# A change to a kernel

A Trainium2 kernel in raw Bass. Each change is traced through the code before it is run; then its result is given, and at the end why.

## The inputs

From the reference program:

~~~python
D_MODEL = 1024
BATCH = 1
SEQ = 256
DEPTH = 2
N_MIXERS = 2
PLE_DIM = 256
FFN_HIDDEN = ((8 * D_MODEL // 3 + 255) // 256) * 256
DA_HEADS = 8
DA_HEAD_DIM = D_MODEL // (2 * DA_HEADS)
Q_BLOCK = 128
NA_HEADS = 16
NA_HEAD_DIM = D_MODEL // NA_HEADS
GRID_W = 64
NA_KR = 8
NA_KC = 16
NORM_EPS = 1e-6
SUBLN_EPS = 1e-5
DEPTH_2 = 1
N_META = 16
D_MIX = D_MODEL
HEAD_DIM = 64
D_ATTN = D_MIX // 2
N_ATTN_HEADS = D_ATTN // HEAD_DIM
D_CONV = D_MIX - D_ATTN
N_CONV_GROUPS = D_CONV // HEAD_DIM
CONV_WIDTH = 3
D_FF = 4 * D_MODEL
EPS = 1e-5
NEG_INF = -1e30
D_IN_PROJ = 3 * D_ATTN + N_ATTN_HEADS + 3 * D_CONV
_drawn_inputs = setup_inputs
def setup_inputs(seed=0):
    out = dict(first_inputs(seed))
    for name, value in second_inputs(seed + 1).items():
        if name != "x":
            out[name + "_2"] = value
    return out
def setup_inputs(seed=0):
    import zlib
    import numpy as np
    out = dict(_drawn_inputs(seed))
    spreads = {}
    factors = {'norm_ple': 4.416,
     'da_lambda_k1': 8.0,
     'da_lambda_q2': 8.0,
     'out_norm_g_2': 3.834,
     'norm_mlp_g_2': 3.586,
     'final_norm_g_2': 2.697}
    for name, (base, spread) in spreads.items():
        noise = np.random.default_rng([zlib.crc32(name.encode()), seed]).standard_normal(out[name].shape)
        drawn = base * np.exp(spread * noise) if base else spread * noise
        out[name] = __import__('jax').numpy.asarray(drawn.astype(out[name].dtype))
    for name, factor in factors.items():
        out[name] = (out[name] * factor).astype(out[name].dtype)
    return out
~~~

## The kernel

This version passes the check below. Parts that the changes do not touch are left out, as marked.

~~~python
import math
from contextlib import ExitStack
import concourse.bass as bass
from concourse import mybir
ALU = mybir.AluOpType
ACT = mybir.ActivationFunctionType
F32 = mybir.dt.float32
F32R = mybir.dt.float32r
I32 = mybir.dt.int32
AX_X = mybir.AxisListType.X
P = 128
D = 1024
S = 256
TB = S // P
META = 16
T = META + S
KD = D // P
X0 = 64
XP = X0 + S
UNIT = 2048
RAW = 4
RING = 4
# ... lines 23 to 34 left out
class Order:
    def __init__(self, sem, keys):
        self.sem = sem
        self.place = {k: n + 1 for n, k in enumerate(keys)}
        assert len(self.place) == len(keys)
    def nth(self, *key):
        return self.place[key]
def two_blocks_kernel(nc, t, out):
    ctx = ExitStack()
    with ctx:
        def sb(name, shape, dt=F32):
            return ctx.enter_context(nc.sbuf_tensor(name, shape, dt))
        def sem(name):
            return ctx.enter_context(nc.semaphore(name))
# ... lines 49 to 62 left out
        PARTS = [("q", 0), ("k", 0), ("v", 0), ("k", 1), ("v", 1), ("q", 2), ("k", 2), ("v", 2), ("q", 3), ("k", 3), ("v", 3)]
# ... lines 64 to 98 left out
        for kh in range(2):
# ... lines 100 to 112 left out
        raw = sb("raw", [P, RAW, UNIT])
        wh = sb("wh", [P, RING, UNIT], F32R)
        wl = sb("wl", [P, RING, UNIT], F32R)
        h = sb("h", [P, TB, D])
        hn = sb("hn", [P, TB, D])
        xh = sb("xh", [P, KD, XP], F32R)
        xl = sb("xl", [P, KD, XP], F32R)
# ... lines 120 to 130 left out
        ident = sb("ident", [P, P])
# ... lines 132 to 148 left out
        gain_cols = sb("gain_cols", [P, KD])
# ... lines 150 to 158 left out
        bank = [ctx.enter_context(nc.psum_tensor(f"bank{i}", [P, 512], F32)) for i in range(8)]
# ... lines 160 to 201 left out
        def tok(b):
            return slice(X0 + b * P, X0 + (b + 1) * P)
        NORMS = ["mix0", "ffn0", "ple0", "mix1", "ffn1", "ple1", "fin1", "mix2", "ffn2", "fin2"]
        BC = [(b, c) for b in range(2) for c in range(2)]
        CB = [(b, c) for c in range(2) for b in range(2)]
        TURNS = []
        for l in range(3):
            TURNS += [(f"mix{l}", *k) for k in CB] + ([("meta", 0, 0)] if l == 0 else [])
            TURNS += [(f"att{l}", b, c) for c in range(2) for b in range(2)]
            TURNS += [(f"ffn{l}", *k) for k in CB]
            if l < 2:
                TURNS += [(f"ple{l}", *k) for k in CB]
        SQ, NRM = [], []
        for n in NORMS:
            if n == "fin1":
                SQ += [(m, b, c) for c in range(2) for m in ("fin1", "mix2") for b in range(2)]
                NRM += [(m, b, c) for c in range(2) for b in range(2) for m in ("fin1", "mix2")]
            elif n != "mix2":
                SQ += [(n, *k) for k in (BC if n == "mix0" else CB)]
                NRM += [(n, *k) for k in (CB if n in LATER else BC)] if n != "mix0" else []
            if n == "mix0":
                SQ.append(("meta", 0, 0))
                NRM.append(("meta", 0, 0))
        ATT = [(l, i) for l in range(3) for i in range(16)]
        ITS = [(l, j, b) for l in range(3) for j in range(ffn_shape[l][0]) for b in range(2)]
        s_raw = [sem(f"raw_landed{i}") for i in range(RAW)]
        s_hi = sem("unit_hi")
        s_lo = sem("unit_lo")
        s_used = sem("unit_used")
        sumsq = Order(sem("sumsq"), SQ)
# ... lines 232 to 239 stand in the diff
        diag_ready = Order(sem("diag_ready"), [("mix0",), ("mix1",), ("mix2",)])
        r_spread = Order(sem("r_spread"), [("mix0",), ("mix1",), ("mix2",)])
        r_ready = Order(sem("r_ready"), [("mix0",), ("mix1",), ("mix2",)])
        k_ready = Order(sem("k_ready"), QUARTERS + [(2, 0), (2, 1)])
        v_ready = Order(sem("v_ready"), QUARTERS + [(2, c) for c in range(3)])
        scored = Order(sem("scored"), ATT)
        shifted = Order(sem("shifted"), ATT)
        exped = Order(sem("exped"), ATT)
        mixed = Order(sem("mixed"), [(0, i) for i in range(16)])
        p_turned = Order(sem("p_turned"), ATT)
        p_copied = Order(sem("p_copied"), ATT)
        valued = Order(sem("valued"), ATT)
        o_out0 = Order(sem("o_out0"), [(0, g) for g in range(4)])
        o_out = Order(sem("o_out"), [(1, g) for g in range(4)] + [(2, g) for g in range(2)])
        head_sq = Order(sem("head_sq"), [(0, 0), (0, 1), (0, 2), (0, 3), (2, 0), (2, 1)])
        heads = Order(sem("heads"), [(0, c, b) for c in range(2) for b in range(2)] + [(2, 0), (2, 1)])
        emb_turned = Order(sem("emb_turned"), [(l,) for l in range(2)])
        emb_hi = Order(sem("emb_hi"), [(l,) for l in range(2)])
        emb_lo = Order(sem("emb_lo"), [(l,) for l in range(2)])
        pp_done = Order(sem("pp_done"), [(l,) for l in range(2)])
        pp_ready = Order(sem("pp_ready"), [(l, b) for l in range(2) for b in range(2)])
# ... lines 261 to 264 left out
        summed = Order(sem("summed"), SUMS)
        gate_e = Order(sem("gate_e"), [(l, n, b) for l in range(2) for n in range(2) for b in range(2)])
# ... lines 267 to 270 left out
        added = Order(sem("added"), RES)
        up_done = Order(sem("up_done"), [(l, j) for l in range(3) for j in range(ffn_shape[l][0])])
        act_e = Order(sem("act_e"), ITS)
        act_a = Order(sem("act_a"), ITS)
        a_turned = Order(sem("a_turned"), ITS)
        a_hi = Order(sem("a_hi"), ITS)
        a_lo = Order(sem("a_lo"), ITS)
# ... lines 278 to 281 left out
        s_x = [sem(f"x_landed{b}") for b in range(TB)]
        s_gain = [sem(f"gain_landed{i}") for i in range(2)]
        s_first = [sem(f"first_unit_landed{k}") for k in range(4)]
        s_gain_first = sem("gain_first_landed")
        s_gturned = sem("gain_first_turned")
        s_gcols = sem("gain_cols_ready")
# ... lines 288 to 308 left out
        s_rkeys = sem("r_keys_ready")
        s_qcopied = sem("q_copied")
        s_kcopied = sem("k_copied")
        s_cdone = sem("c_blocks_done")
        s_udone = sem("u_blocks_done")
        s_bdone = sem("b_first_half_done")
        s_c = sem("c_over_rms")
        s_cu = sem("cu_ready")
        s_y = sem("y_ready")
        s_ysq = sem("y_squared")
        s_ysum = sem("y_squares_summed")
        s_yroot = sem("y_roots_ready")
        s_yspread = sem("y_roots_spread")
        s_ynormed = sem("y_normed")
        s_residual = sem("residual_normed")
        s_store = sem("stored")
        def used(eng, u):
            eng.wait_ge(s_used, u + 1)
        def wait(eng, order, *key):
            eng.wait_ge(order.sem, order.nth(*key))
        def split_count(u):
            return 4 * (u + 1) if u < 2 else u + 7
        def turn_bank(name, b, c):
            if (name, c) == ("mix0", 1):
                return bank[4 + b]
            if name in ("att0", "att1") and c == 0:
                return bank[b]
            return bank[6 + b]
        def up_bank(j, b):
            return bank[2 * b] if j == 0 else bank[4 + b]
        def pp_bank(b, n):
            return bank[4 + n] if b == 0 else bank[2 * n]
        SLOTS = 12
        STEPS = [[]] + [[s] for s in range(8)] + [[], [8], [9], [10], [11], [], [], [12], [13]]
        TAIL = 14
        def part_of_slot(slot):
            return PARTS[2 + slot // 2]
        def part_bank(part, c):
            return bank[(PARTS.index((part, c)) + 1) % 4]
        GROUP = (4, 4, 8)
        STEPS_2 = [[], [0], [1, 2]] + [[2 * n - 3, 2 * n - 2] for n in range(3, 11)] + [[]] * 4
        PROB_2 = (0, 256, 640, 896)
        def prob_2(s, n):
            flat = prob[:, :, :].rearrange("p a b -> p (a b)")
# ... lines 353 to 355 left out
        def head_rows(half):
            return slice(64 * half, 64 * half + 64)
# ... lines 358 to 361 left out
        def _(sp):
            for b in range(TB):
                sp.dma_start(h[:, b, :], t["x"][0].rearrange("(b p) n -> p b n", p=P)[:, b, :]).then_inc(s_x[b], 16)
            for i in range(NU):
                if i >= RAW:
                    sp.wait_ge(s_lo, split_count(i - RAW))
                dst = raw[:, i % RAW, :]
                dst = dst.rearrange("p (k n) -> p k n", n=units[i][-1][1])
                if i == 0:
                    for k in range(4):
                        sp.dma_start(dst[:, k, :], units[0][0][2][:, k, :]).then_inc(s_first[k], 16)
                    continue
                for c0, c1, src in units[i]:
                    sp.dma_start(dst[:, :, c0:c1], src).then_inc(s_raw[i % RAW], 16)
# ... lines 376 to 379 left out
        landed = []
        count = [0] * RAW
        for i in range(NU):
            count[i % RAW] += 16 * len(units[i]) if i else 0
            landed.append(count[i % RAW])
        @block.gpsimd
        def _(pool):
# ... lines 387 to 398 left out
            link(nc.gpsimd.memset(ident[:, :], 0.0))
            nc.gpsimd.affine_select(out=ident[:, :], in_=ident[:, :], compare_op=ALU.not_equal, fill=1.0, base=0,
# ... lines 401 to 407 left out
            pool.wait_ge(s_raw[1], landed[1])
# ... lines 409 to 412 left out
            with nc.allow_non_contiguous_dma("biases and convolution weights, a few KB"):
# ... lines 414 to 418 left out
                for at in (0, 64):
                    pool.dma_start(bf[at:at + 8, :], t["b_f_2"].rearrange("a h -> h a")).then_inc(s_small, 16)
# ... lines 421 to 456 left out
            wait(pool, turned, "mix1", 1, 1)
# ... lines 458 to 500 left out
        def _(act):
            own = [0]
            split = [0]
# ... lines 504 to 507 left out
            def split_to(n):
                while split[0] < min(n, NU):
                    i = split[0]
                    act.wait_ge(s_raw[i % RAW], landed[i])
                    if i >= RING:
                        used(act, i - RING)
                    nc.scalar.activation(wh[:, i % RING, :], raw[:, i % RAW, :], ACT.Copy).then_inc(s_hi, 1)
                    split[0] += 1
            def square(name, b, c, junk, src=h):
                i = 4 * NORMS.index(name) + 2 * b + c
                nc.scalar.activation(junk, src[:, b, 512 * c:512 * c + 512], ACT.Square, scale=D ** -0.5,
                                     accum_out=stat[:, i:i + 1]).then_inc(sumsq.sem, 1)
            def squares_and_turns(stage, name, c):
                for b in range(TB):
                    i = 2 * c + b
                    wait(act, added, stage, c, b)
                    square(name, b, c, prob[:, i, :] if i < 3 else pt[:, 0, :])
                    turn_hi(name, b, c)
            def turn_hi(name, b, c):
                wait(act, turned, name, b, c)
                nc.scalar.activation(xh[:, 4 * c:4 * c + 4, tok(b)],
                                     turn_bank(name, b, c)[:, :].rearrange("p (k s) -> p k s", k=4),
                                     ACT.Copy).then_inc(turned_hi.sem, 1)
# ... lines 531 to 561 stand in the diff
                    square("mix0", b, c, hn[:, b, 512 * c:512 * c + 512])
            act.wait_ge(s_meta, 32)
            nc.scalar.activation(meta_n, meta_s, ACT.Square, scale=D ** -0.5,
                                 accum_out=stat[0:META, 40:41]).then_inc(sumsq.sem, 1)
            split_to(4)
            wait(act, turned, "meta", 0, 0)
            nc.scalar.activation(xh[:, :, X0 - META:X0], bank[6][:, 0:P].rearrange("p (k s) -> p k s", k=KD),
                                 ACT.Copy).then_inc(turned_hi.sem, 1)
            act.wait_ge(s_lamr, 1)
            nc.scalar.activation(lam[:, 2:4], lam[:, 0:2], ACT.Exp).then_inc(s_lamr, 1)
            def exponentials(l, s):
                if s >= 16:
                    return
                g, b = s // 2, s % 2
                wait(act, shifted, l, s)
                if l < 2:
                    for m in range(2):
                        ins = nc.scalar.activation(prob[:, s % 3, 256 * m:256 * m + 256], prob[:, s % 3, 256 * m:256 * m + 256],
                                                   ACT.Exp, scale=-1.0, bias=row_neg[:, s % 3, m:m + 1],
                                                   accum_out=row_sum[:, b, 2 * g + m:2 * g + m + 1])
                    ins.then_inc(exped.sem, 1)
                else:
                    n = META + P * (b + 1)
                    nc.scalar.activation(prob_2(s, n), prob_2(s, n), ACT.Exp, scale=-1.0,
                                         bias=row_neg[:, s % 4, 0:1],
                                         accum_out=row_sum[:, b, g:g + 1]).then_inc(exped.sem, 1)
            def copy_turned(l, i):
# ... lines 589 to 594 left out
                nc.scalar.activation(pt[:, i % 2, 0:n], bank[6][:, 0:n], ACT.Copy).then_inc(p_copied.sem, 1)
            def attention_step(l, s):
# ... lines 597 to 603 left out
                if l == 0 and 0 <= e < 16 and e % 4 == 3:
                    g = e // 4
                    wait(act, valued, 0, e)
                    nc.scalar.activation(hn[:, :, 256 * g:256 * g + 256],
                                         bank[7][:, :].rearrange("p (b n) -> p b n", b=TB), ACT.Copy).then_inc(o_out0.sem, 1)
# ... lines 609 to 613 left out
                    for b in range(TB):
                        for m in range(2):
                            at, col = P * (2 * b + m), 4 * b + 2 * (g % 2) + m
                            ins = nc.scalar.activation(p_in[:, at:at + P], hn[:, b, P * (2 * g + m):P * (2 * g + m + 1)],
                                                       ACT.Square, accum_out=hst_m[:, 8 * (g // 2) + col:8 * (g // 2) + col + 1])
                    ins.then_inc(head_sq.sem, 1)
            def spread_root(name, src):
                wait(act, r_spread, name)
                nc.scalar.activation(r_cols[:, META:T], src[:, 0:S], ACT.Copy).then_inc(r_ready.sem, 1)
            def feed_forward(l):
                n_it, kt, dn = ffn_shape[l]
                name = f"ffn{l}"
                for j in range(n_it):
# ... lines 627 to 631 left out
                    for b in range(TB):
# ... lines 633 to 638 left out
                        if l < 2:
                            ins = nc.scalar.activation(e_s[:, b, 0:256], up_bank(j, b)[:, 0:256], ACT.Tanh,
                                                       scale=r_half[:, LATER.index(name), b:b + 1])
# ... lines 642 to 645 left out
                    for b in range(TB):
                        wait(act, a_turned, l, j, b)
                        nc.scalar.activation(ah[:, 0:256 * kt].rearrange("p (k s) -> p k s", s=S)[:, :, b * P:(b + 1) * P],
                                             bank[6 + b][:, 0:kt * P].rearrange("p (k s) -> p k s", s=P),
                                             ACT.Copy).then_inc(a_hi.sem, 1)
                split_to(first["down", l, n_it - 1] + dn + 3)
            for l in range(LAYERS):
                def q_out(c):
# ... lines 654 to 656 left out
                    for m in range(2 * c, 2 * c + (4 if c == 0 else 2)):
                        ins = nc.scalar.activation(q_t[:, m, :], q_t[:, m, :], ACT.Identity, scale=HEAD_SCALE,
                                                   bias=bias_q8[:, m:m + 1])
                    ins.then_inc(q_ready.sem, 1)
                def v_copy(c):
                    used(act, first["v", 0, c])
                    cols = slice(256 * c, 256 * c + 256)
                    for b in range(TB):
                        ins = nc.scalar.activation(v_s[:, b, cols], part_bank("v", c)[:, S * b:S * b + S], ACT.Copy,
                                                   scale=rstd[:, b:b + 1])
# ... lines 667 to 669 left out
                spread_root(f"mix{l}", bank[4])
# ... lines 671 to 673 left out
                nc.scalar.activation(ah[:, 512:1024], bank[6][:, :], ACT.Copy).then_inc(emb_hi.sem, 1)
# ... lines 675 to 694 left out
                def pp_out(b):
# ... lines 696 to 701 left out
                    for n in range(2):
                        ins = nc.scalar.activation(pp[:, b, 512 * n:512 * n + 512], pp_bank(b, n)[:, :], ACT.Copy, scale=0.5)
# ... lines 704 to 710 left out
                for n in range(2):
                    u = first["gate", l] + 2 * n
                    if n == 1:
                        turns_hi(f"mix{l + 1}", 0)
                    else:
                        split_to(u + 5)
                    for b in range(TB):
# ... lines 718 to 726 left out
                        nc.scalar.activation(prob[:, b, :], bank[2 * b + 1 if n == 0 else 4 + b][:, :], ACT.Tanh,
                                             scale=r_half[:, LATER.index(name), b:b + 1]).then_inc(gate_e.sem, 1)
# ... lines 729 to 733 left out
                    if l == 1:
                        for b in range(TB):
                            wait(act, normed, "fin1", b, n)
                            at = 2 * T + 512 * (2 * n + b)
                            square("mix2", b, n, b_reg[:, at:at + 512], w1)
                turns_hi(f"mix{l + 1}", 1)
# ... lines 740 to 742 left out
            for b in range(TB):
                ins = nc.scalar.activation(h[:, b, :], w1[:, b, :], ACT.Copy, scale=r_one[:, b:b + 1])
# ... lines 745 to 748 left out
            for half in range(2):
                rows = head_rows(half)
                for m in range(2):
                    ins = nc.scalar.activation(qx[rows, 4 * m + half:4 * m + half + 3:2, :],
                                               bank[m][rows, :].rearrange("p (g s) -> p g s", g=2), ACT.Copy, scale=HEAD_SCALE)
# ... lines 754 to 757 left out
            for half in range(2):
                rows = head_rows(half)
                for m in range(4):
                    ins = nc.scalar.activation(kx[rows, 2 * m + half, :], bank[4 + m][rows, 0:T], ACT.Copy)
# ... lines 762 to 764 left out
            nc.scalar.activation(f_e, f_e, ACT.Exp, scale=-1.0).then_inc(s_fe, 1)
# ... lines 766 to 768 left out
            nc.scalar.activation(kx[64:72, 0:8:2, :], f_c[64:72, :].unsqueeze(1).to_broadcast([8, 4, T]),
                                 ACT.Copy).then_inc(s_kcum, 1)
# ... lines 771 to 785 left out
            for i in range(2):
                act.wait_ge(s_ynormed, i + 1)
                nc.scalar.activation(xh[:, 4 + 2 * i:6 + 2 * i, X0:XP], y_s[:, 2 * i:2 * i + 2, :],
                                     ACT.Copy).then_inc(turned_hi.sem, 1)
# ... lines 790 to 796 left out
        def _(pe):
            def unit(u):
                pe.wait_ge(s_lo, split_count(u))
                return wh[:, u % RING, :], wl[:, u % RING, :]
# ... lines 801 to 805 left out
            def x_of(k, cols):
                return xh[:, k, cols], xl[:, k, cols]
            def need(name, b, c):
                wait(pe, turned_lo, name, b, c)
            def turn(name, b, c):
                if c == 1 and name != "mix0" and not name.startswith("att"):
                    need(name, b, 0)
                for k in range(4):
                    ins = nc.tensor.transpose(turn_bank(name, b, c)[:, k * P:(k + 1) * P],
                                              (h if name == "mix0" else hn)[:, b, (4 * c + k) * P:(4 * c + k + 1) * P],
                                              ident[:, :])
                ins.then_inc(turned.sem, 1)
            def norm_turn(name, b, c):
                wait(pe, normed, name, b, c)
                turn(name, b, c)
# ... lines 821 to 823 left out
            def tokens_unit(u, kh, banks, name, first_kh, last_kh, cols=(tok(0), tok(1)), signal=None, fine=False):
                w_hi, w_lo = (w.rearrange("p (k n) -> p k n", k=4) for w in unit(u))
                for b, c in enumerate(cols):
                    if name and b < TB:
                        need(name, b, kh)
# ... lines 829 to 835 left out
                    elif kh == last_kh and signal:
                        ins.then_inc(signal, 1)
                    yield
            def features_unit(u, kh, dst, shared, cols, name, fine=False, free=None, signal=None):
                w_hi, w_lo = (w.rearrange("p (k n) -> p k n", k=4) for w in unit(u))
                for b in range(TB):
                    need(name, b, kh)
                for m in range(4):
                    if free and kh == 0:
                        free(m)
                    cleared = shared and m % 2 == 1
                    for k in range(4):
                        ins = three(dst(m), (w_hi[:, k, m * P:(m + 1) * P], w_lo[:, k, m * P:(m + 1) * P]),
                                    x_of(4 * kh + k, cols), kh == 0 and k == 0 and not cleared,
                                    kh == 1 and k == 3)
                    if m == 3:
                        ins.then_inc(s_used, 1)
                    elif signal and kh == 1:
                        ins.then_inc(signal, 1)
                    if fine or m % 2 == 1:
                        yield
            def first_unit(steps, name, spots):
                for at, _ in enumerate(steps):
                    if at in spots:
                        norm_turn(name, spots.index(at), 1)
# ... lines 861 to 869 stand in the diff
                                        x_of(4 * kh + k, cols), kh == 0 and k == 0 and m % 2 == 0, kh == 1 and k == 3)
                    ins.then_inc(s_used, 1)
            def run(steps):
                for _ in steps:
                    pass
            def spread_root(name, dst):
                wait(pe, diag_ready, name)
                pe.wait_ge(s_ident, 3)
                nc.tensor.matmul(dst[:, 0:S], ones[:, :], diag, start=True, stop=True).then_inc(r_spread.sem, 1)
            def pair(first_bank):
                return lambda m: bank[first_bank + m // 2][:, 256 * (m % 2):256 * (m % 2) + 256]
            def score(l, s):
                if s < 16:
                    g, b = s // 2, s % 2
                    if l < 2:
                        if s >= 1:
                            wait(pe, shifted, l, s - 1)
                        if s % 4 == 0:
                            wait(pe, q_ready, l, s // 4 if s >= 8 else 0)
                            wait(pe, k_ready, l, s // 4)
                        for m in range(2):
                            half = slice(64 * m, 64 * m + 64)
# ... lines 892 to 904 left out
            def apply(l, s):
                i = s - 2
                if 0 <= i < 16:
# ... lines 908 to 915 left out
                    if l < 2:
                        for m in range(1 if l == 0 else 2):
                            for kb in range(2):
                                cols = slice(256 * m + P * kb, 256 * m + P * kb + P)
                                ins = nc.tensor.transpose(dst[:, cols], prob[:, i % 3, cols], ident[:, :])
                    else:
                        for c in range(b + 2):
                            ins = nc.tensor.transpose(dst[:, P * c:P * c + P], prob_2(i, 384)[:, P * c:P * c + P], ident[:, :])
                    ins.then_inc(p_turned.sem, 1)
                i = s - 3
                if 0 <= i < 16:
# ... lines 927 to 939 left out
                    elif l == 1:
# ... lines 941 to 956 left out
            def feed_forward(l):
                n_it, kt, dn = ffn_shape[l]
                name = f"ffn{l}"
                def a_turn(j, b):
# ... lines 961 to 963 left out
                    for k in range(kt):
                        ins = nc.tensor.transpose(bank[6 + b][:, k * P:(k + 1) * P],
                                                  a_s[:, b, k * P:(k + 1) * P], ident[:, :])
# ... lines 967 to 975 left out
                for j in range(1, n_it + 1):
# ... lines 977 to 985 left out
                    for d in range(dn):
# ... lines 987 to 991 left out
                        for at, (b, k, n) in enumerate(parts):
                            if d == 0:
                                wait(pe, a_lo, l, j - 1, b)
                            cols = slice(S * (2 * d + k) + b * P, S * (2 * d + k) + (b + 1) * P)
                            ins = three(bank[2 * b + n][:, :], (ah[:, cols], al[:, cols]),
                                        (w_hi[:, k, 512 * n:512 * n + 512], w_lo[:, k, 512 * n:512 * n + 512]),
                                        j == 1 and d == 0 and k == 0, last and k == 1)
                            if at == 7:
                                ins.then_inc(s_used, 1)
                            elif last and k == 1:
                                ins.then_inc(summed.sem, 1)
                            if j < n_it and d == dn - 1 and at % 4 == 3:
                                a_turn(j, b)
            def meta_turn():
                wait(pe, normed, "meta", 0, 0)
                for k in range(KD):
                    ins = nc.tensor.transpose(bank[6][:, META * k:META * k + META], meta_n[:, k * P:(k + 1) * P],
                                              ident[0:META, 0:META])
                ins.then_inc(turned.sem, 1)
            pe.wait_ge(s_ident, 1)
            for l in range(LAYERS):
                mix = f"mix{l}"
                if l == 0:
                    pe.wait_ge(s_gain_first, 16)
                    nc.tensor.transpose(bank[3][:, 0:KD], gain_rows[:, :], ident[0:KD, 0:KD]).then_inc(s_gturned, 1)
                    for c in range(2):
                        for b in range(TB):
                            pe.wait_ge(s_x[b], 16)
                            turn(mix, b, c)
                x_cols = slice(X0, XP)
                def quarter(part, c):
                    u = first[part, l, c]
                    dst = part_bank(part, c)
                    at = PARTS.index((part, c))
                    if at >= 3:
                        before, bc = PARTS[max(at - 4, 0)]
                        wait(pe, {"q": q_ready, "k": k_ready, "v": v_ready}[before], l, bc)
                    w_hi, w_lo = (w.rearrange("p (k n) -> p k n", k=KD) for w in unit(u))
                    for i in range(2):
# ... lines 1031 to 1037 stand in the diff
                                ins = three(dst[:, half], (w_hi[:, k, i * P:(i + 1) * P], w_lo[:, k, i * P:(i + 1) * P]),
                                            x_of(k, x_cols), i == 0 and k == 0, k == KD - 1)
                        if i == 1:
                            ins.then_inc(s_used, 1)
                        yield
                u = first["q", l, 0]
                if l == 0:
                    first_pair(x_cols)
                    meta_turn()
                else:
                    first_unit(features_unit(u, 0, pair(0), True, x_cols, mix, fine=True), mix, (1, 2))
                    run(features_unit(u + 1, 1, pair(0), True, x_cols, mix))
                spread_root(mix, bank[4])
                run(quarter("k", 0))
                pe.wait_ge(s_emb, 16 * (l + 1))
                if l == 0:
                    need("meta", 0, 0)
                for b in range(TB):
                    for k in range(2):
                        ins = nc.tensor.transpose(bank[6][:, S * k + b * P:S * k + (b + 1) * P],
                                                  p_s[:, b, k * P:(k + 1) * P], ident[:, :])
                ins.then_inc(emb_turned.sem, 1)
                def head_turns(c):
                    for b in range(TB):
# ... lines 1062 to 1065 left out
                        turn(f"att{l}", b, c)
# ... lines 1067 to 1095 left out
                for b in range(TB):
                    if b == 1:
                        norm_turns(name, 0)
                    for n in range(2):
                        for k in range(2):
                            cols = slice(512 + S * k + b * P, 512 + S * k + (b + 1) * P)
# ... lines 1102 to 1106 left out
                for n in range(2):
                    if n == 1:
                        wait(pe, pp_ready, l, 0)
                    for kh in range(2):
# ... lines 1111 to 1113 left out
                        if n == 1 and kh == 1:
                            next(steps)
                            norm_turns(f"mix{l + 1}", 0)
                        run(steps)
            every, x_cols = slice(X0 - META, XP), slice(X0, XP)
# ... lines 1119 to 1125 left out
            for c, n in enumerate((P, P, META)):
                nc.tensor.matmul(bank[3][0:n, T + c:T + c + 1], r_cols[:, P * c:P * c + n], ident[:, 0:1], start=True, stop=True)
# ... lines 1128 to 1131 left out
            chunks = (slice(X0 - META, X0 - META + P), slice(X0 - META + P, X0 - META + 2 * P), slice(XP - META, XP))
# ... lines 1133 to 1157 left out
            for slot, _ in enumerate(mix_units()):
# ... lines 1159 to 1162 left out
                if slot == 13:
                    for b in range(TB):
                        wait(pe, heads, 2, b)
                        turn("att2", b, 0)
            pe.wait_ge(s_cu, 4)
            for at, _ in enumerate(tokens_unit(first["wo", 2], 0, (bank[0], bank[2]), "att2", 0, 1, fine=True)):
                if at == 5:
# ... lines 1170 to 1176 left out
            for at, _ in enumerate(tokens_unit(first["wo", 2] + 1, 0, (bank[1], bank[3]), "att2", 0, 1, fine=True)):
                if at == 3:
                    pe.wait_ge(s_yroot, 1)
                    need("att2", 1, 0)
                    for i in range(2):
                        for m in (2 * i, 2 * i + 1):
                            for b in range(TB):
                                ins = nc.tensor.transpose(bank[6 + i][:, S * (m % 2) + b * P:S * (m % 2) + (b + 1) * P],
                                                          y_root[:, b, m * P:(m + 1) * P], ident[:, :])
                        ins.then_inc(s_yspread, 1)
            need("att2", 1, 1)
# ... lines 1188 to 1194 left out
        def _(dve):
            own = [0]
            split = [0]
# ... lines 1198 to 1201 left out
            def split_to(n):
                while split[0] < min(n, NU):
                    i = split[0]
                    dve.wait_ge(s_hi, split_count(i))
                    nc.vector.tensor_tensor(wl[:, i % RING, :], raw[:, i % RAW, :],
                                            wh[:, i % RING, :].bitcast(F32), ALU.subtract).then_inc(s_lo, 1)
                    split[0] += 1
# ... lines 1209 to 1231 left out
            def norm(name, b, r_):
# ... lines 1233 to 1235 left out
                for c in range(2):
                    cols = slice(512 * c, 512 * c + 512)
# ... lines 1238 to 1240 left out
            def scale_half(name, b, c, src=h, dst=hn):
# ... lines 1242 to 1244 left out
                cols = slice(512 * c, 512 * c + 512)
# ... lines 1246 to 1253 left out
            def diagonal(name, r_):
                for b in range(TB):
                    ins = nc.vector.tensor_scalar(diag[:, b * P:(b + 1) * P], ident[:, :], r_[:, b:b + 1], None, ALU.mult)
                ins.then_inc(diag_ready.sem, 1)
            def turn_lo(name, b, c):
                wait(dve, turned_hi, name, b, c)
                dst = (slice(None), slice(4 * c, 4 * c + 4), tok(b))
                nc.vector.tensor_tensor(xl[dst], turn_bank(name, b, c)[:, :].rearrange("p (k s) -> p k s", k=4),
                                        xh[dst].bitcast(F32), ALU.subtract).then_inc(turned_lo.sem, 1)
# ... lines 1263 to 1283 left out
            def attention_step(l, s):
                if s < 16:
# ... lines 1286 to 1289 left out
                    if l < 2:
                        for m in range(2):
                            hd = g if l == 0 else 2 * g + m
                            ins = nc.vector.tensor_tensor_reduce(
                                out=prob[:, s % 3, 256 * m:256 * m + 256], in0=bank[4 + m][:, 0:256],
                                in1=near[:, hd, P - P * b:P - P * b + 256], scale=-1.0, scalar=3.0e38,
                                op0=ALU.add, op1=ALU.min, accum_out=row_neg[:, s % 3, m:m + 1])
                        ins.then_inc(shifted.sem, 1)
                    else:
                        n = META + P * (b + 1)
                        nc.vector.tensor_tensor_reduce(
                            out=prob_2(s, n), in0=bank[4 + s % 2][:, 0:n], in1=causal[:, b, 0:n], scale=-1.0,
# ... lines 1302 to 1304 left out
                if l == 0 and 0 <= i < 16:
# ... lines 1306 to 1311 left out
                    nc.vector.scalar_tensor_tensor(out=prob[:, i % 3, 0:256], in0=prob[:, i % 3, 0:256],
                                                   scalar=r_[:, 0:1], in1=prob[:, i % 3, 256:512],
                                                   op0=ALU.mult, op1=ALU.subtract).then_inc(mixed.sem, 1)
# ... lines 1315 to 1332 left out
            def head_norms(c):
                if c == 0:
                    dve.wait_ge(s_small, 16 * 9)
                for b in range(TB):
                    for m in range(4):
                        dst = hn[:, b, 512 * c + P * m:512 * c + P * (m + 1)]
                        at = 8 * c + 4 * b + m
                        ins = nc.vector.scalar_tensor_tensor(out=dst, in0=dst, scalar=hst[:, at:at + 1],
                                                             in1=sub_gain[:, :], op0=ALU.mult, op1=ALU.mult)
                    ins.then_inc(heads.sem, 1)
            def head_sums(g):
                wait(dve, head_sq, 2, g)
                for b in range(TB):
                    at = 8 * b + 4 * g
                    ins = nc.vector.tensor_reduce(hst_m[:, at:at + 4],
# ... lines 1348 to 1372 left out
            def feed_forward(l):
# ... lines 1374 to 1376 left out
                for j in range(n_it):
# ... lines 1378 to 1388 left out
                                                           scalar=r_sq[:, i_, b:b + 1], in1=up_bank(j, b)[:, 256:512],
                                                           op0=ALU.mult, op1=ALU.mult).then_inc(act_a.sem, 1)
                        else:
                            nc.vector.scalar_tensor_tensor(out=a_s[:, b, :], in0=e_s[:, b, :],
                                                           scalar=r_sq[:, i_, b:b + 1], in1=up_bank(j, b)[:, :],
                                                           op0=ALU.mult, op1=ALU.mult).then_inc(act_a.sem, 1)
                    split_to(u + 2 + (dn if j else 0) + 3)
                    for b in range(TB):
                        wait(dve, a_hi, l, j, b)
                        v = (slice(None), slice(None), slice(b * P, (b + 1) * P))
                        nc.vector.tensor_tensor(al[:, 0:256 * kt].rearrange("p (k s) -> p k s", s=S)[v],
                                                bank[6 + b][:, 0:kt * P].rearrange("p (k s) -> p k s", s=P),
                                                ah[:, 0:256 * kt].bitcast(F32).rearrange("p (k s) -> p k s", s=S)[v],
                                                ALU.subtract).then_inc(a_lo.sem, 1)
                u = first["down", l, n_it - 1] + dn
                split_to(u + 3)
                def done(n, b):
                    if (n, b) == (1, 1):
                        used(dve, u - 1)
# ... lines 1408 to 1436 stand in the diff
            dve.wait_ge(s_meta, 32)
            link(nc.vector.tensor_scalar(stat[0:META, 40:41], stat[0:META, 40:41], EPS_2, None, ALU.add))
            inv_root(rstd[0:META, 20:21], stat[0:META, 40:41])
            nc.vector.scalar_tensor_tensor(out=meta_n, in0=meta_s, scalar=rstd[0:META, 20:21], in1=meta_gain,
                                           op0=ALU.mult, op1=ALU.mult).then_inc(normed.sem, 1)
            split_to(4)
            wait(dve, turned_hi, "meta", 0, 0)
            nc.vector.tensor_tensor(xl[:, :, X0 - META:X0], bank[6][:, 0:P].rearrange("p (k s) -> p k s", k=KD),
                                    xh[:, :, X0 - META:X0].bitcast(F32), ALU.subtract).then_inc(turned_lo.sem, 1)
            dve.wait_ge(s_lamv, 64)
            for m in range(2):
                ins = nc.vector.tensor_tensor_reduce(out=lam_out, in0=lams[:, 2 * m, :], in1=lams[:, 2 * m + 1, :],
                                                     scale=1.0, scalar=0.0, op0=ALU.mult, op1=ALU.add,
                                                     accum_out=lam[:, m:m + 1])
                if m == 0:
                    link(ins)
            ins.then_inc(s_lamr, 1)
            dve.wait_ge(s_dist, 1)
# ... lines 1455 to 1461 left out
            nc.vector.tensor_scalar(lam[:, 0:1], lam[:, 2:3], lam[:, 3:4], LAM_INIT, ALU.subtract, ALU.add).then_inc(s_lamr, 1)
            dve.wait_ge(s_lamr, 3)
            for l in range(LAYERS):
# ... lines 1465 to 1467 left out
                def q_over_rms(c):
                    used(dve, first["q", l, c] + (1 if c == 0 else 0))
                    wait(dve, r_ready, f"mix{l}")
# ... lines 1471 to 1490 left out
                def v_out(c):
# ... lines 1492 to 1494 left out
                    cols = slice(256 * c, 256 * c + 256)
                    src = part_bank("v", c)[:, :].rearrange("p (b n) -> p b n", b=TB)
                    dve.wait_ge(s_bv, 16)
                    for b in range(TB):
                        at = 2 * NORMS.index("mix1") + b
                        ins = nc.vector.scalar_tensor_tensor(out=v_s[:, b, cols], in0=src[:, b, :], scalar=rstd[:, at:at + 1],
# ... lines 1501 to 1508 left out
                nc.vector.tensor_tensor(al[:, 512:1024], bank[6][:, :], ah[:, 512:1024].bitcast(F32),
                                        ALU.subtract).then_inc(emb_lo.sem, 1)
# ... lines 1511 to 1542 left out
                for n in range(2):
                    if n == 1:
                        split_to(first["gate", l] + 6)
                        turns_lo(f"mix{l + 1}", 0)
# ... lines 1547 to 1566 left out
                turns_lo(f"mix{l + 1}", 1)
# ... lines 1568 to 1587 left out
            nc.vector.tensor_tensor(wf_out_l, wf_twice, wf_out.bitcast(F32), ALU.subtract).then_inc(s_wf, 1)
# ... lines 1589 to 1601 left out
            link(nc.vector.scalar_tensor_tensor(out=f_z, in0=f_z, scalar=0.0, in1=f_e, op0=ALU.min, op1=ALU.subtract))
# ... lines 1603 to 1606 left out
            def v_chunk(c):
# ... lines 1608 to 1611 left out
                rows = slice(0, META if c == 2 else P)
# ... lines 1613 to 1680 left out
            for i in range(2):
                wait(dve, turned_hi, "att2", i, 1)
                dst = (slice(None), slice(4 + 2 * i, 6 + 2 * i), slice(X0, XP))
                nc.vector.tensor_tensor(xl[dst], y_s[:, 2 * i:2 * i + 2, :], xh[dst].bitcast(F32),
                                        ALU.subtract).then_inc(turned_lo.sem, 1)
# ... lines 1686 to 1692 left out
LATER = ["ffn0", "ple0", "mix1", "ffn1", "ple1", "ffn2"]
# ... lines 1694 to 1708 left out
~~~

## The check

Each version is built for the chip and then run in the instruction-level simulator with its race detector on. The run must end, and the outputs must be finite and agree with the reference within bounds. A version can fail by a data race, a semaphore race, a deadlock, NaN or inf, wrong values, a read of memory that it has not written, or a refusal by the build. The simulator fills memory that was never written with NaN and refuses most reads of bytes that still belong to an earlier tile.

## Change 1, to the kernel above

~~~diff
--- before.py
+++ after.py
@@ -232,8 +232,12 @@
         normed = Order(sem("normed"), NRM)
         rooted = Order(sem("rooted"), [(n,) for n in LATER if n != "mix1"])
         turned = Order(sem("turned"), [k for k in TURNS if (k[0], k[2]) != ("att2", 1)])
-        turned_hi = Order(sem("turned_hi"), TURNS)
-        turned_lo = Order(sem("turned_lo"), TURNS)
+        HALVED = [k for k in TURNS if (k[0], k[2]) != ("mix0", 0)]
+        turned_hi = Order(sem("turned_hi"), HALVED)
+        turned_lo = Order(sem("turned_lo"), HALVED)
+        FIRST = [(k, 0) for k in range(4)] + [(k, 1) for k in range(4)]
+        first_hi = Order(sem("first_blocks_hi"), FIRST)
+        first_lo = Order(sem("first_blocks_lo"), FIRST)
         QUARTERS = [(l, c) for l in range(2) for c in range(4)]
         q_ready = Order(sem("q_ready"), [(l, c) for l in range(2) for c in (0, 2, 3)])
         q_scaled = Order(sem("q_scaled"), [(1, 0), (1, 2), (1, 3), (2, 0), (2, 1)])
@@ -531,31 +535,35 @@
             def turns_hi(name, c):
                 for b in range(TB):
                     turn_hi(name, b, c)
+            def gained_hi(b, c, k):
+                return nc.scalar.activation(xh[:, 4 * c + k, tok(b)], turn_bank("mix0", b, c)[:, k * P:(k + 1) * P], ACT.Copy,
+                                            scale=gain_cols[:, 4 * c + k:4 * c + k + 1])
             def first_turn_hi(b, c):
                 wait(act, turned, "mix0", b, c)
                 for k in range(4):
-                    ins = nc.scalar.activation(xh[:, 4 * c + k, tok(b)], turn_bank("mix0", b, c)[:, k * P:(k + 1) * P], ACT.Copy,
-                                               scale=gain_cols[:, 4 * c + k:4 * c + k + 1])
+                    ins = gained_hi(b, c, k)
                 ins.then_inc(turned_hi.sem, 1)
-            def split_blocks(u):
-                for k in range(4):
-                    if u == 0:
-                        act.wait_ge(s_first[k], 16)
-                    elif k == 0:
-                        act.wait_ge(s_raw[u], landed[u])
-                    nc.scalar.activation(wh[:, u, 512 * k:512 * k + 512], raw[:, u, 512 * k:512 * k + 512],
-                                         ACT.Copy).then_inc(s_hi, 1)
-                split[0] = u + 1
+            def split_block(u, k):
+                nc.scalar.activation(wh[:, u, 512 * k:512 * k + 512], raw[:, u, 512 * k:512 * k + 512],
+                                     ACT.Copy).then_inc(s_hi, 1)
             act.dma_start(gain_rows[:, :], t["norm_mix"][0].rearrange("(k p) -> k p", p=P)).then_inc(s_gain_first, 16)
             act.wait_ge(s_gturned, 1)
             nc.scalar.activation(gain_cols[:, :], bank[3][:, 0:KD], ACT.Copy).then_inc(s_gcols, 1)
             act.wait_ge(s_gcols, 1)
-            for b in range(TB):
-                first_turn_hi(b, 0)
-            split_blocks(0)
+            wait(act, turned, "mix0", 0, 0)
+            for k in range(4):
+                gained_hi(0, 0, k).then_inc(first_hi.sem, 1)
+            wait(act, turned, "mix0", 1, 0)
+            for k in range(4):
+                gained_hi(1, 0, k).then_inc(first_hi.sem, 1)
+                act.wait_ge(s_first[k], 16)
+                split_block(0, k)
             for b in range(TB):
                 first_turn_hi(b, 1)
-            split_blocks(1)
+            act.wait_ge(s_raw[1], landed[1])
+            for k in range(4):
+                split_block(1, k)
+            split[0] = 2
             split_to(3)
             for b in range(TB):
                 for c in range(2):
@@ -861,9 +869,12 @@
             def first_pair(cols):
                 for kh in range(2):
                     w_hi, w_lo = (w[:, kh, :].rearrange("p (k n) -> p k n", k=4) for w in (wh, wl))
-                    for b in range(TB):
-                        need("mix0", b, kh)
                     for k in range(4):
+                        for b in range(TB):
+                            if kh == 0:
+                                wait(pe, first_lo, k, b)
+                            elif k == 0:
+                                need("mix0", b, 1)
                         pe.wait_ge(s_lo, 4 * kh + k + 1)
                         for m in range(4):
                             ins = three(pair(0)(m), (w_hi[:, k, m * P:(m + 1) * P], w_lo[:, k, m * P:(m + 1) * P]),
@@ -1031,7 +1042,8 @@
                         half = slice(S * i, S * i + S)
                         for k in range(KD):
                             if part == "v":
-                                need(mix, i, k // 4)
+                                if (l, k // 4) != (0, 0):
+                                    need(mix, i, k // 4)
                                 ins = three(dst[:, half], x_of(k, tok(i)), (w_hi[:, k, :], w_lo[:, k, :]),
                                             i == 0 and k == 0, k == KD - 1)
                             else:
@@ -1408,29 +1420,35 @@
                     else:
                         wait(dve, summed, f"dn{l}", n, b)
                 add_scale(f"dn{l}", f"ple{l}" if l < 2 else None, done)
+            def gained_lo(b, c, k):
+                at = 4 * c + k
+                return nc.vector.scalar_tensor_tensor(out=xl[:, at, tok(b)],
+                                                      in0=turn_bank("mix0", b, c)[:, k * P:(k + 1) * P],
+                                                      scalar=gain_cols[:, at:at + 1], in1=xh[:, at, tok(b)].bitcast(F32),
+                                                      op0=ALU.mult, op1=ALU.subtract)
             def first_turn_lo(b, c):
                 wait(dve, turned_hi, "mix0", b, c)
                 for k in range(4):
-                    at = 4 * c + k
-                    ins = nc.vector.scalar_tensor_tensor(out=xl[:, at, tok(b)],
-                                                         in0=turn_bank("mix0", b, c)[:, k * P:(k + 1) * P],
-                                                         scalar=gain_cols[:, at:at + 1], in1=xh[:, at, tok(b)].bitcast(F32),
-                                                         op0=ALU.mult, op1=ALU.subtract)
+                    ins = gained_lo(b, c, k)
                 ins.then_inc(turned_lo.sem, 1)
-            def split_blocks(u):
-                for k in range(4):
-                    at = slice(512 * k, 512 * k + 512)
-                    dve.wait_ge(s_hi, 4 * u + k + 1)
-                    nc.vector.tensor_tensor(wl[:, u, at], raw[:, u, at], wh[:, u, at].bitcast(F32),
-                                            ALU.subtract).then_inc(s_lo, 1)
-                split[0] = u + 1
+            def split_block(u, k):
+                at = slice(512 * k, 512 * k + 512)
+                dve.wait_ge(s_hi, 4 * u + k + 1)
+                nc.vector.tensor_tensor(wl[:, u, at], raw[:, u, at], wh[:, u, at].bitcast(F32),
+                                        ALU.subtract).then_inc(s_lo, 1)
             dve.wait_ge(s_gcols, 1)
-            for b in range(TB):
-                first_turn_lo(b, 0)
-            split_blocks(0)
+            for k in range(4):
+                wait(dve, first_hi, k, 0)
+                gained_lo(0, 0, k).then_inc(first_lo.sem, 1)
+            for k in range(4):
+                wait(dve, first_hi, k, 1)
+                gained_lo(1, 0, k).then_inc(first_lo.sem, 1)
+                split_block(0, k)
             for b in range(TB):
                 first_turn_lo(b, 1)
-            split_blocks(1)
+            for k in range(4):
+                split_block(1, k)
+            split[0] = 2
             split_to(3)
             diagonal("mix0", row_roots("mix0", EPS))
             wait(dve, sumsq, "meta", 0, 0)
~~~

### Trace

1. Hunks in the diff's order.
 - Semaphores: `turned_hi` and `turned_lo` lose the keys ("mix0", b, 0). New orders `first_hi` and `first_lo` have eight keys each.
 - ScalarE: `first_turn_hi(b, 0)` becomes single `gained_hi` copies. They read `bank[6 + b]`, write `xh`, and increment `first_hi`. `split_blocks` becomes `split_block`, interleaved with b = 1, touching `raw`, `wh` and `s_hi`.
 - TensorE: `first_pair` waits on `first_lo` per (k, b) for kh = 0.
 - TensorE: the "v" quarter drops `need` for l = 0, k < 4.
 - VectorE: `gained_lo` reads `bank[6 + b]`, `gain_cols` and `xh`, and writes `xl`. It increments `first_lo`. `split_block` writes `wl` and increments `s_lo`.

2. Renumbering. `TURNS` begins (mix0,0,0), (mix0,1,0), (mix0,0,1), (mix0,1,1), (meta,0,0). The filter tests `(k[0], k[2])`, that is name and c, so `HALVED` begins (mix0,0,1) = 1, (mix0,1,1) = 2, meta = 3. ScalarE and VectorE each make one increment for `first_turn_*(0, 1)`, one for (1, 1), then one for meta. The counts agree. Every later key moves down by two and two increments are gone, so later waits keep their meaning.

3. Do the new orders count in the issued order? `FIRST` gives (0,0)..(3,0) = 1..4 and (0,1)..(3,1) = 5..8. ScalarE issues `gained_hi(0, 0, k)` for k = 0..3, then `gained_hi(1, 0, k)`, each with `.then_inc(first_hi.sem, 1)`. VectorE waits 1, 2, 3, 4, then 5, 6, 7, 8, and increments `first_lo` in the same order. Each semaphore has one incrementing engine, and the Trainium skill's PSUM page calls those queues strict FIFO. No other increment can meet these waits.

4. First unit's weights. ScalarE passes `act.wait_ge(s_first[k], 16)` before `split_block(0, k)`, and `s_hi` becomes k + 1. VectorE waits `4 * u + k + 1`: 1 for k = 0, 4 for k = 3. For u = 1, ScalarE first waits `s_raw[1]` for `landed[1]`, and VectorE waits 5..8. `s_lo` ends at 8, which is `split_count(1)`. Both engines set `split[0] = 2` before `split_to(3)`, so the next unit is 2. No unit is skipped or split twice.

5. Could the interleaving hang? ScalarE needs `turned` for (mix0, 0, 0) and (mix0, 1, 0), then `s_first[k]`, which only DMAs raise. It waits for no VectorE result there. VectorE waits only for `first_hi` and `s_hi`: `gained_lo(1, 0, k)` needs `first_hi` = 5 + k, and the following split needs `s_hi` = k + 1. ScalarE produces these alternately in that very order. TensorE issues all four mix0 turns before `first_pair`. There is no cycle.

6. Does `first_pair` see all its operands? At kh = 0, k = 0 it waits `first_lo` 1 and 5, and `s_lo` 1. At k = 3 it waits 4 and 8, and `s_lo` 4. A matmul at k reads `xh[:, k, X0:XP]` and `xl` over both token blocks. VectorE's write of `xl` follows its wait on ScalarE's `xh` copy, so `first_lo` covers both. At kh = 1, k = 0 it needs turned_lo 1 and 2, for features 4..7. The reads are covered.

7. The shortened "v" wait. For l = 0 and k in 0..3 no `need` is issued. TensorE has already run `first_pair(x_cols)` before any quarter, where `first_lo` reached 8. For k in 4..7 the key (mix0, i, 1) exists. For l = 1 the condition is true for every k. This closes on `first_pair(x_cols)` preceding `run(quarter("k", 0))`.

8. Reuse of banks 6 and 7 by TensorE. `meta_turn` writes `bank[6]` after `first_pair`. By then `first_lo` = 8, so VectorE has finished with banks 6 and 7, and the `first_hi` = 8 it waited for shows that ScalarE has too. `spread_root` writes `bank[4]` after kh = 1 waited for (mix0, b, 1). The TensorE writes are ordered.

9. Operands. `gained_hi` and `gained_lo` use the old operand forms: PSUM and SBUF inputs, an F32R output, and `gain_cols` as a pointer scalar. VectorE has one PSUM tensor input. Both engines wait `s_gcols` before the first use. No new form is added.

10. Do ScalarE and VectorE now use one PSUM bank at once? Previously `first_turn_hi(b, 0)` made four reads of `bank[6 + b]` and only the last incremented `turned_hi`. VectorE began on that bank after ScalarE had left it. Now `gained_hi(0, 0, 0)` raises `first_hi` to 1, and ScalarE goes straight on to `gained_hi(0, 0, 1)`, reading `bank[6][:, 128:256]` with no wait between. VectorE's `wait(dve, first_hi, 0, 0)` passes at 1, and `gained_lo(0, 0, 0)` reads `bank[6][:, 0:128]`. All 128 partitions are covered by both, so all four quadrants are shared.

11. Does anything order that pair? ScalarE's k = 1 copy increments `first_hi` to 2, which VectorE awaits only before its own k = 1. ScalarE never waits on `first_lo`. So `gained_hi(0, 0, 1)` and `gained_lo(0, 0, 0)` are unordered, and likewise k = 2 against k = 1 and k = 3 against k = 2. In bank 7, `gained_hi(1, 0, 1)` comes after a weight split on ScalarE, but that gives no order against `gained_lo(1, 0, 0)`.

12. Are two reads harmless? They touch disjoint columns and neither writes, so as an ordinary byte race they would be. The Trainium skill's PSUM page says otherwise for the bank: ScalarE read with VectorE read on one bank and quadrant raises `PSUM_COLLISION`, disjoint columns included, and colliding readers mostly return wrong data. The printed handoffs elsewhere keep this rule: `turn_lo` waits for `turned_hi` of the whole bank, `a_lo` waits for `a_hi`, and `emb_lo` follows `emb_hi`.

13. The c = 1 half. `first_turn_hi(b, 1)` still increments once after all four copies of `bank[4 + b]`, and `first_turn_lo` waits for it. That half keeps the bank exclusive. The conflict is confined to banks 6 and 7 in the first blocks.

14. Weighing. Counts, waits, operand coverage and progress all close. The remaining fault is the bank overlap of steps 10 to 12. It arises right after the first block copy, before any matmul, and overlap is likely because ScalarE proceeds at once. The doubt is whether the detector counts two reads of a bank as a conflict. By the hardware rule they are one. The forecast is a PSUM bank conflict between ScalarE and VectorE on `bank[6]`.

Verdict before the run: it fails with a data race (chance of passing: 44 in 100).

### Result

The version failed with a data race.

~~~text
PsumBankConflict: PSUM bank conflict (core 0): DVE READ(bank6) and the earlier Activation READ(bank6) both use PSUM bank 6, partitions 0-31, and nothing orders them: the earlier instruction is Activation instruction #6 and engine DVE is only synchronized with Activation instructions through #3.
Prior Instruction I-696 : ACT Activation out=[dt.float32r@xh_set+1024:[[2560, 128], [1, 128]]] in=[dt.float32@bank6_set+384:[[512, 128], [1, 128]], 0, dt.float32@gain_cols_set+3:[[8, 128], [1, 1]], 0] func=ActivationFunctionType.Copy  update:S[first_blocks_hi]++1
Current Instruction I-8515 : DVE TensorScalarPtr wait:S[first_blocks_hi]>=1 out=[dt.float32r@xl_set+64:[[2560, 128], [1, 128]]] in=[dt.float32@bank6_set:[[512, 128], [1, 128]], dt.float32@gain_cols_set:[[8, 128], [1, 1]], dt.float32@xh_set+64:[[2560, 128], [1, 128]]] op0=AluOpType.mult reverse0=False op1=AluOpType.subtract reverse1=False apply_transpose=False is_tensor_scalar_addr=False is_scalar_tensor_tensor=True is_tensor_tensor_scan=False negate_second_output=False  update:S[first_blocks_lo]++1
~~~

## Trying a fix

Steps 10 to 12 found this. Activation #6, reading `bank6_set+384`, is `gained_hi(0, 0, 3)`; DVE reads `bank6_set` in `gained_lo(0, 0, 0)` after `first_hi` 1, hence #3. Each bank needs its fourth copy awaited, bank 7 too, so its copies must precede weight waits.

~~~diff
--- before.py
+++ after.py
@@ -557,4 +557,5 @@
             for k in range(4):
                 gained_hi(1, 0, k).then_inc(first_hi.sem, 1)
+            for k in range(4):
                 act.wait_ge(s_first[k], 16)
                 split_block(0, k)
@@ -1439,8 +1440,8 @@
             dve.wait_ge(s_gcols, 1)
             for k in range(4):
-                wait(dve, first_hi, k, 0)
+                wait(dve, first_hi, 3, 0)
                 gained_lo(0, 0, k).then_inc(first_lo.sem, 1)
             for k in range(4):
-                wait(dve, first_hi, k, 1)
+                wait(dve, first_hi, 3, 1)
                 gained_lo(1, 0, k).then_inc(first_lo.sem, 1)
                 split_block(0, k)
~~~

VectorE waits for counts 4 and 8, so ScalarE has left `bank[6]` and `bank[7]` before VectorE reads each. All increments remain, and ScalarE awaits no VectorE result there, so no cycle arises. TensorE still starts each k by `first_lo` and `s_lo`. The early stop may hide a later fault, but the counts and the shortened "v" wait close on recounting, so a pass is likely. Chance of passing: 90 in 100.

The patched version passed the check.

The pass confirms that awaiting the fourth copy cures the conflict under the check; the patched version was not run on a chip. It gives up the per-block overlap of `gained_hi` and `gained_lo` within a bank, and the interleaving of ScalarE's b = 1 copies with weight splits. "must precede weight waits" is false: waiting for 8 would suffice in the old order too. That move was not tested alone.

## Why change 1 failed

The Trainium skill's PSUM page states the deciding rule: a ScalarE read and a VectorE read of one bank × quadrant at once collide, even at disjoint columns.

Before the change, `first_turn_hi` raised `turned_hi` once, after all four copies, and `first_turn_lo` waited for it.

By that page a chip would be harmed when the reads overlap: error 1004, and mostly wrong data for colliding readers. That was not run for this kernel.

The trace in hindsight. The forecast was right, and steps 10 to 12 decided it. Step 11 lists neighbouring pairs; the message names k = 3 against k = 0, which the same missing order covers. Step 12's "`emb_lo` follows `emb_hi`" rests on left-out lines: the wait before that subtraction is not printed. Step 14's doubt, "whether the detector counts two reads of a bank as a conflict", is settled: it does. The patched version keeps the counts of steps 2 and 4, and its pass bears them out. It changes VectorE's waits of step 3 and ScalarE's interleaving of step 5, so it does not test those as the change wrote them.

To carry over. When a handoff between two of TensorE, ScalarE and VectorE is made finer than a PSUM bank × quadrant, check that each access by one engine to that bank × quadrant is ordered, before or after, against each access by the other, reads against reads included.
